# A change to a kernel

A Trainium2 kernel in raw Bass. Each change is traced through the code before it is run; then its result is given, and at the end why.

## The inputs

From the reference program:

~~~python
D_MODEL = 1024
BATCH = 1
SEQ = 512
DEPTH = 2
GRID_W = 64
CTX_LEN = 256
N_MIXERS = 2
EPS = 1e-6
NEG_INF = -1e30
GLA_HEADS = 4
GLA_DK = D_MODEL // 2
GLA_DV = D_MODEL
GLA_HK = GLA_DK // GLA_HEADS
GLA_HV = GLA_DV // GLA_HEADS
GLA_GATE_RANK = 16
GLA_GATE_NORM = 16.0
GLA_CHUNK = 64
GLA_IN = 2 * GLA_DK + 2 * GLA_DV + 2 * GLA_GATE_RANK
SWA_HEADS = 16
SWA_KV_HEADS = 2
SWA_HD = 64
SWA_WINDOW = 128
SWA_BLOCK = 128
SWA_Q = SWA_HEADS * SWA_HD
SWA_KV = SWA_KV_HEADS * SWA_HD
SWA_QKV = SWA_Q + 2 * SWA_KV
ROPE_THETA = 10000.0
FFN_HIDDEN = ((8 * D_MODEL + 3 * 256 - 1) // (3 * 256)) * 256
kernel_name = "hybrid_gla_swa_sink_prefix_dit"
f32 = jnp.float32
_drawn_inputs = setup_inputs
def setup_inputs(seed: int = 0) -> dict:
    key = jax.random.key(seed)
    ks = jax.random.split(key, 20)
    n_gla = (DEPTH + 1) // 2
    n_swa = DEPTH // 2
    D = D_MODEL
    def nrm(k, shape, s):
        return jax.random.normal(k, shape, f32) * s
    return {
        "x": nrm(ks[0], (BATCH, SEQ, D), 1.0),
        "c": nrm(ks[1], (BATCH, D), 1.0),
        "ctx": nrm(ks[2], (BATCH, CTX_LEN, D), 1.0),
        "c_ctx": nrm(ks[3], (D,), 1.0),
        "w_ada": nrm(ks[4], (DEPTH, D, 6 * D), 0.5 * D ** -0.5),
        "b_ada": nrm(ks[5], (DEPTH, 6 * D), 0.01),
        "norm_mix": 1.0 + nrm(ks[6], (DEPTH, D), 0.02),
        "norm_ffn": 1.0 + nrm(ks[7], (DEPTH, D), 0.02),
        "gla_w_in": nrm(ks[8], (n_gla, D, GLA_IN), D ** -0.5),
        "gla_w_gate_up": nrm(ks[9], (n_gla, 2, GLA_GATE_RANK, GLA_DK), GLA_GATE_RANK ** -0.5),
        "gla_b_gate_up": nrm(ks[10], (n_gla, 2, GLA_DK), 0.1),
        "gla_w_o": nrm(ks[11], (n_gla, GLA_DV, D), GLA_DV ** -0.5),
        "gla_o_norm": 1.0 + nrm(ks[12], (n_gla, GLA_HV), 0.02),
        "swa_w_qkv": nrm(ks[13], (n_swa, D, SWA_QKV), D ** -0.5),
        "swa_b_qkv": nrm(ks[14], (n_swa, SWA_QKV), 0.01),
        "swa_w_o": nrm(ks[15], (n_swa, SWA_Q, D), SWA_Q ** -0.5),
        "swa_sinks": nrm(ks[16], (n_swa, SWA_HEADS), 0.5),
        "ffn_w_in": nrm(ks[17], (DEPTH, D, 2 * FFN_HIDDEN), D ** -0.5),
        "ffn_w_out": nrm(ks[18], (DEPTH, FFN_HIDDEN, D), FFN_HIDDEN ** -0.5),
        "norm_final": 1.0 + nrm(ks[19], (D,), 0.02),
    }
def setup_inputs(seed=0):
    import zlib
    import numpy as np
    out = dict(_drawn_inputs(seed))
    spreads = {}
    factors = {'b_ada': 3.748,
     'norm_mix': 6.835,
     'norm_ffn': 6.624,
     'gla_b_gate_up': 6.378,
     'gla_o_norm': 8.0,
     'swa_b_qkv': 37.402,
     'swa_sinks': 8.0,
     'norm_final': 8.071}
    for name, (base, spread) in spreads.items():
        noise = np.random.default_rng([zlib.crc32(name.encode()), seed]).standard_normal(out[name].shape)
        drawn = base * np.exp(spread * noise) if base else spread * noise
        out[name] = __import__('jax').numpy.asarray(drawn.astype(out[name].dtype))
    for name, factor in factors.items():
        out[name] = (out[name] * factor).astype(out[name].dtype)
    return out
~~~

## The kernel

This version passes the check below. Parts that the changes do not touch are left out, as marked.

~~~python
import concourse.bass as bass
import numpy as np
from concourse import mybir
from concourse.alu_op_type import AluOpType as ALU
F32 = mybir.dt.float32
F32R = mybir.dt.float32r
BF16 = mybir.dt.bfloat16
I32 = mybir.dt.int32
U8 = mybir.dt.uint8
ACT = mybir.ActivationFunctionType
AX = mybir.AxisListType
P = 128
D = 1024
DC = D // P
# ... lines 15 to 17 left out
CTX, LAT = (0, LC), (LC, T)
# ... lines 19 to 28 left out
QK0, V0, R0, GO0, F0 = 0, 4, 8, 12, 16
FFN_SLABS = FC + 4 * len(PARTS)
PARTS0 = [(0, 4), (4, 4), (8, 4), (12, 3), (15, 3), (18, 4)]
HT = T // 2
SEVEN, IN0, OUT0, UNIT_AT = {}, {}, {}, {}
for part_, (f_, fc_) in enumerate(PARTS0):
    n_ = F0 + f_ + 4 * part_
    for j_ in range(fc_):
# ... lines 37 to 43 stand in the diff
        if part_ < 3 or part_ < 5 and e_ % 2 == 0:
            UNIT_AT[n_ + fc_ + e_] = 12 + len(UNIT_AT)
assert len(UNIT_AT) == 28
KV0 = F0 + FC + 4 * len(PARTS0)
Q0 = KV0 + 1
SO0 = Q0 + 4
F1 = SO0 + 4
N_SLABS = F1 + FFN_SLABS
N_UNITS = 2 * 6 * D // 256 - 8
R_SLOTS = GO0 - R0
V_BADA, V_NMIX, V_NFFN, V_NFIN, V_BG, V_ON, V_BQ, V_C, V_CC = 0, 96, 112, 128, 136, 144, 146, 156, 164
NVEC = 172
def trunk(nc, x, c, ctx_in, c_ctx, w_ada, b_ada, norm_mix, norm_ffn, gla_w_in, gla_w_gate_up, gla_b_gate_up,
# ... lines 57 to 83 left out
    ADA = W + 4 * SLAB
    ada_w = at("ada_w", ADA, [P, DC, 256])
# ... lines 86 to 101 left out
    TM = A + 2 * DC * ROW
# ... lines 103 to 109 left out
    ada_pre.append(ada_w)
# ... lines 111 to 114 left out
    c_pre = at("c_pre", TM + 41984, [P, DC, 32])
# ... lines 116 to 145 left out
    u_acc = [at(f"u_acc{j}", TM + o, [P, 2, 256]) for j, o in enumerate((32768, 37504))]
# ... lines 147 to 165 left out
    vec = small("vec", [P, NVEC])
    mods = small("mods", [P, 96, 2])
# ... lines 168 to 182 left out
    den = small("den", [P, 4])
# ... lines 184 to 205 left out
    ada_done, row_ok, turned, mod_ok = sem("ada_done"), sem("row_ok"), sem("turned"), sem("mod_ok")
# ... lines 207 to 214 left out
    bw_done, br_ok, ua_ok = sems("bw_done", "br_ok", "ua_ok")
    ul_ok, up_ok, or_ok = sems("ul_ok", "up_ok", "or_ok")
# ... lines 217 to 240 left out
    H_BASE = {0: 0, 1: 16, 2: 32, 3: 40}
    KV_EDGE, AMUL_BASE = 1, 5
    def raw_hi(e, ch, s):
        return rs_hi[:, ch, s[0] - LC:s[1] - LC] if e == 2 else h_hi[:, ch, s[0]:s[1]]
    def raw_lo(e, ch, s):
        return rs_lo[:, ch, s[0] - LC:s[1] - LC] if e == 2 else h_lo[:, ch, s[0]:s[1]]
    def has_unit(n):
# ... lines 248 to 256 stand in the diff
        return (24 if 4 <= a < 8 else 8 if 8 <= a < 12 else 16) + 2 * a
    FREE_BEFORE = {9: 8, 10: 9, 11: 10, 12: 11}
    PRE = (0, 4, 1, 5, 2, 6, 3, 7)
    def raw_of(n):
        if n == Q0 + 1:
            return ada_w
        if Q0 + 1 < n < SO0:
# ... lines 264 to 324 left out
    def _(sp):
        def load_slab(n, i, pieces, kc=8):
            if n == QK0 + 2:
                sp.wait_ge(whi_ok, 1)
            elif Q0 < n < SO0:
                if n == Q0 + 1:
                    sp.wait_ge(ada_done, N_UNITS)
# ... lines 332 to 338 left out
        def cols(w, c0, kc=8, r0=0):
            def pieces(s):
                m = kc // 2
                for a, b in ((0, m), (m, kc)):
# ... lines 343 to 351 left out
        def load_unit(a, i=0):
            if a == 0:
                sp.wait_ge(pre_done, 7)
            else:
                sp.wait_ge(ada_done, a + i)
            if a == 8:
                sp.wait_ge(inter_done, 2 * STEPS * GH)
            l, e = (0, unit_cols(a) // 2) if a < 16 else (1, a - 16)
            sp.dma_start(ada_w[:, :, :], w_ada[l][:, bass.ds((e + i) * 256, 256)].rearrange("(k p) n -> p k n", p=P))\
# ... lines 361 to 403 left out
        for n in range(V0, R0 + 4):
# ... lines 405 to 410 left out
        def ffn(l, n0):
            n = n0
            for f0, fc in PARTS:
                j0 = 0
                for pairs in ((1, 1, 1, 1), (4,), (2, 1))[PARTS.index((f0, fc))]:
# ... lines 416 to 420 left out
                n += fc
                with sp.Fori(0, 2) as i:
                    for e in range(2):
                        load_slab(n + e, i, cols(ffn_w_out[l], i * 512 + e * 256, fc, f0 * P))
                n += 4
        for n in range(F0, KV0):
            if n in IN0:
                load_slab(n, 0, gate_up(ffn_w_in[0], IN0[n]))
            else:
                part, e, fc = OUT0[n]
                load_slab(n, 0, cols(ffn_w_out[0], e * 256, fc, PARTS0[part][0] * P))
            if n in UNIT_AT:
                load_unit(UNIT_AT[n])
# ... lines 434 to 462 left out
    def _(pool):
        ready = [0]
        def step(ins):
            ready[0] += 1
            ins.then_inc(const_ok, 1)
            pool.wait_ge(const_ok, ready[0])
# ... lines 469 to 484 left out
        assert ready[0] == N_CONST, ready[0]
# ... lines 486 to 500 left out
        for ch in range(DC - 1):
            pool.wait_ge(x_ok, X_BASE["ffn1"] + ch + 1)
            pool.tensor_scalar(y_fin[:, ch, :], xT[:, ch, LC:T], vec[:, V_NFIN + ch:V_NFIN + ch + 1], None, ALU.mult)\
                .then_inc(yf_ok, 1)
    @block.tensor
    def _(pe):
        def mm(o, w, r, start, stop, skip=False):
            return pe.matmul(o, w, r, start=start, stop=stop, skip_group_check=skip)
        def slab(n, i, rhs, segs, kc=8, before={}, k_wait=None, turns=None, by_chunk=False, sums=None, between=None,
             joint=False):
            s = n % 2
            b0 = slab_banks(n)
            pe.wait_ge(wlo_ok, w_no(n) + 2 * i)
            if n in FREE_BEFORE:
                m = FREE_BEFORE[n]
                pe.wait_ge(out_free[m % 2], m // 2 + 1)
            if n >= 2:
                pe.wait_ge(out_free[s], n // 2 + i)
            passes = [((0,), segs), ((1,), segs)] if by_chunk else [((0, 1), segs)] if joint or len(segs) == 1 else \
                [((0, 1), (LAT,)), ((0, 1), (CTX,))]
            for z, (chunks, sgs) in enumerate(passes):
                for k in range(kc):
                    if (z, k) in before:
                        before[z, k]()
                    if z == 0 and k == 2 and turns is not None:
                        unit_turn(turns, 2 * i)
                    if z == len(passes) - 1 and k == kc - 1 and sums is not None:
                        unit_sum(sums, 2 * i)
                    if k_wait and z == 0:
                        k_wait(k)
                    x_hi, x_lo = rhs(k)
                    for sg in reversed(sgs):
                        for ch in chunks:
                            blk = slice(ch * P, (ch + 1) * P)
                            for j, (w, r) in enumerate(((hi_of(n), x_hi), (hi_of(n), x_lo), (w_lo[s], x_hi))):
                                last = mm(seg(b0, ch, sg), w[:, k, blk], r(sg), start=(k == 0 and j == 0 and
                                          not (sg == CTX and ch == 1)), stop=(k == kc - 1 and j == 2),
                                          skip=(sg == CTX))
                if chunks == (0,):
                    last.then_inc(front_done, 1)
                    if between is not None:
                        between()
            last.then_inc(slab_done, 1)
        def h_in(k):
# ... lines 545 to 547 left out
        def a4_in(k):
# ... lines 549 to 553 left out
        def unit(a, i=0):
            pe.wait_ge(mod_ok, a + 1 + i)
            pe.wait_ge(in_unit, 16 * (a + 1) + i * 16)
            for k in range(DC):
                g = 32 * (k % 4)
                last = mm(ps[g:g + 32, 6 * 512:6 * 512 + 256], c_pre[:, k, :], ada_w[:, k, :], k < 4, k >= 4)
            last.then_inc(ada_done, 1)
        def unit_sum(a, i=0):
            pe.wait_ge(mod_ok, a + 1 + i)
            pe.wait_ge(ada_done, a + 1 + i)
            u = u_acc[u_set(a)][:, :, :].rearrange("p m (e n) -> p (m e) n", n=P)
            for g in range(4):
                last = mm(bank(7, 0, P)[32 * g:32 * g + 32, :], ones[:, 0:32], u[:, :, 32 * g:32 * g + 32], True, True)
            last.then_inc(turned, 1)
        def unit_turn(a, i=0):
            pe.wait_ge(row_ok, a - V0 + 1 + i)
            for e in range(2):
                last = mm(bank(6, 2 * e, 2), u_row[:, e * P:(e + 1) * P], sel[:, :], True, True)
            last.then_inc(turned, 1)
# ... lines 573 to 582 left out
        def pre_unit(q):
# ... lines 584 to 586 left out
            for k in range(DC):
                last = mm(pre_rows(q)[32 * (k % 4):32 * (k % 4) + 32, :], c_pre[:, k, :], ada_pre[q][:, k, :],
# ... lines 589 to 671 left out
        def first_slab(n, e, segs, turn=None):
            s, b0 = n % 2, slab_banks(n)
            m = stats_no[0]
            stats_no[0] += 1
            tiles = range(TILES) if len(segs) == 2 else range(2, TILES)
            pe.wait_ge(wlo_ok, w_no(n))
            pe.wait_ge(out_free[s], n // 2)
            for k in range(DC):
                if k == 2 and turn is not None:
                    unit_turn(turn)
                if k == 3:
                    if turn is not None:
                        pe.wait_ge(mod_ok, turn + 2)
                    statistics(m, tiles)
                if k == 4:
                    spread(m, tiles)
                if k == 6:
                    pe.wait_ge(rbs_ok, e + 1)
                    pe.wait_ge(sh_ok, 2 * e + 2)
                    for j, w in enumerate((w_hi, w_lo)):
                        for c_ in range(DC):
                            g = 32 * (c_ % 4)
                            last = mm(bank(7, 0, 256)[g:g + 32, :], sh_c[:, c_, :], w[s][:, c_, :].bitcast(F32),
                                      j == 0 and c_ < 4, j == 1 and c_ >= 4)
                    last.then_inc(bw_done, 1)
                pe.wait_ge(rl_ok, 8 * e + k + 1)
                for sg in reversed(segs):
                    for ch in range(2):
                        blk = slice(ch * P, (ch + 1) * P)
                        for j, (w, r) in enumerate(((w_hi, raw_hi), (w_hi, raw_lo), (w_lo, raw_hi))):
                            last = mm(seg(b0, ch, sg), w[s][:, k, blk], r(e, k, sg), start=(k == 0 and j == 0 and
                                      not (sg == CTX and ch == 1)), stop=(k == DC - 1 and j == 2), skip=(sg == CTX))
                last.then_inc(kf_done, 1)
            pe.wait_ge(br_ok, e + 1)
            for ch in range(2):
                last = mm(bank(7, 2 * ch, 2), b_row[:, ch * P:(ch + 1) * P], sel[:, :], True, True)
            last.then_inc(slab_done, 1)
        def h_wait(l, per):
            return lambda k: pe.wait_ge(h_ok, H_BASE[l] + per * (k + 1))
        BOTH = (CTX, LAT)
        slab(QK0 + 2, 0, h_in, BOTH, before={(0, 1): lambda: unit_sum(0), (1, 5): lambda: unit_sum(1)})
        slab(QK0 + 3, 0, h_in, BOTH, before={(1, 2): lambda: unit_sum(2)})
        pe.wait_ge(gwl_ok, 1)
        pe.wait_ge(mod_ok, V0)
        for k in range(DC):
            for sg in reversed(BOTH):
# ... lines 718 to 721 left out
        def gate_pre(h, d):
            for sg in BOTH:
# ... lines 724 to 726 left out
        for n in range(V0, V0 + 4):
# ... lines 728 to 730 left out
            for t in range(TILES):
                if t == 1 and n > V0:
                    unit_turn(n - 1)
                if t == 2 and n == V0:
                    pe.wait_ge(gl_ok, 1)
                    unit_sum(n - 1)
                if t == 2 + int(n == V0):
                    pe.wait_ge(mod_ok, n + 1)
                    gate_pre((n - V0) // 2, (n - V0) % 2)
# ... lines 740 to 745 left out
            pe.wait_ge(za_ok, n - V0 + 1)
            unit(n)
# ... lines 748 to 751 left out
        def fill(h, k, ch):
# ... lines 753 to 758 left out
            for sg in reversed(BOTH):
# ... lines 760 to 772 left out
        def scores_in(h):
            pe.wait_ge(qd_ok, 2 * h + 2)
            pe.wait_ge(ki_ok, 2 * h + 2)
            if h == 0:
                pe.wait_ge(out_free[1], V0 // 2 + 2)
# ... lines 778 to 813 left out
        for h in range(GH):
# ... lines 815 to 820 left out
            if h == 0:
                unit_turn(R0 - 1)
# ... lines 823 to 833 left out
            if h == 0:
                pe.wait_ge(mod_ok, R0 + 1)
# ... lines 836 to 863 left out
        for n in range(GO0, F0):
# ... lines 865 to 868 left out
                pe.wait_ge(f1_ok, GH)
            slab(n, 0, go_in, BOTH, joint=first, before={(0, 1): lambda: tail_stats(3, 6), (0, 3): lambda: spread(4, range(TILES))}
                 if first else {}, k_wait=(lambda k: pe.wait_ge(go_ok, k + 1)) if first else None,
                 turns=unit_of(n) - 1 if n > GO0 else None)
            unit(unit_of(n))
        def ffn(l, n0, segs, per):
            n, done = n0, l * FC
# ... lines 876 to 882 stand in the diff
                    for e in range(2):
                        slab(m + e, i, h_in, segs)
                if after:
                    for e in range(2):
                        m = n + fc - 2 + e
                        slab(m, 0, h_in, segs)
                n += fc
                done += fc
                def ready(k, done=done, fc=fc):
                    if k in (0, fc - 1):
                        pe.wait_ge(a_ok, done - (k == 0))
                with pe.Fori(0, 2 - int(l == 1 and after)) as i:
                    for e in range(2):
                        slab(n + e, i, a_in, segs, kc=fc, k_wait=ready)
                if l == 1 and after:
                    slab(n + 2, 0, a_in, segs, kc=fc)
                    slab(n + 3, 0, a_in, segs, kc=fc, by_chunk=True, between=early_result)
                n += 4
        def product(n, j):
# ... lines 902 to 909 left out
                pe.wait_ge(g_ok, q + 1)
            pe.wait_ge(fl_ok, 7 * q + j + 1)
            o = bank(slab_banks(n) + (0, 1, 2, 0, 1, 0, 2)[j], 0, HT)
            low = form_from(n, j, w_lo, t_lo)
            x_hi, x_lo = token_form(j)
            for k in range(4):
                for i, (w, x) in enumerate(((form_hi[j], x_hi), (form_hi[j], x_lo), (low, x_hi))):
# ... lines 917 to 939 stand in the diff
                pe.wait_ge(vt_ok, 1)
            slab(n, 0, h_in, (LAT,), k_wait=h_wait(2, 1) if n == Q0 else None, by_chunk=n > Q0)
            if n == Q0:
                pe.wait_ge(vb_ok, 1)
                for t in range(TILES):
                    f = 6 * 512 + 256 + t * P
                    last = pe.transpose(ps[:, f:f + P], vT[:, t * P:(t + 1) * P], ident[:, :])
# ... lines 947 to 977 left out
        def turn(p):
# ... lines 979 to 997 left out
        def weighted(u, half):
            b, g, m = u // 4, (u // 2) % 2, u % 2
            tiles = tiles_of(b)
            if half == 0:
# ... lines 1002 to 1005 left out
            for j in (range(2), range(2, len(tiles)))[half]:
# ... lines 1007 to 1010 left out
            if half == 1:
# ... lines 1012 to 1036 left out
        for p in range(NS // 2 + 3):
# ... lines 1038 to 1040 left out
            if 1 <= p <= NS // 2:
                turn(p - 1)
# ... lines 1043 to 1048 left out
        for n in range(SO0 + 1, F1):
            slab(n, 0, so_in, (LAT,))
# ... lines 1051 to 1080 left out
    def _(act):
        def split(n, i=0, kc=8):
# ... lines 1083 to 1086 left out
            act.activation(hi_of(n)[:, 0:kc, :], raw_of(n)[:, 0:kc, :], ACT.Copy).then_inc(whi_ok, 1)
        def unit_row(a, i=0):
            act.wait_ge(ada_done, a + 1 + i)
            act.activation(u_row[:, :], bank(6, 0, 256), ACT.Copy).then_inc(row_ok, 1)
# ... lines 1091 to 1113 left out
        def modulate(l, e, segs, sh, c0, c1):
            for ch in range(c0, c1):
                if e < 2:
                    act.wait_ge(kf_done, 8 * e + ch + 1)
                for s in segs:
                    m = H_BASE[l] + ch * len(segs) + segs.index(s)
                    act.wait_ge(t_ok, m + 1)
                    act.activation(h_hi[:, ch, s[0]:s[1]], scaled_t[ch % 2][:, s[0]:s[1]], ACT.Identity,
                                   bias=mods[:, sh + ch, int(s == CTX):int(s == CTX) + 1]).then_inc(hh_ok, 1)
                if l == 1:
                    for s in segs:
                        last = act.activation(h_full[:, ch, s[0]:s[1]], scaled_t[ch % 2][:, s[0]:s[1]], ACT.Identity,
                                              bias=mods[:, sh + ch, int(s == CTX):int(s == CTX) + 1])
# ... lines 1127 to 1139 left out
        act.activation(c_pre[:, :, 0], vec[:, V_C:V_C + 8], ACT.Silu)
        act.activation(c_pre[:, :, 1], vec[:, V_CC:V_CC + 8], ACT.Silu).then_inc(c_ok, 1)
# ... lines 1142 to 1144 left out
        def modulate_in(ch):
            for s in (CTX, LAT):
                act.wait_ge(t_ok, 2 * ch + int(s == LAT) + 1)
                act.activation(h_hi[:, ch, s[0]:s[1]], tmp[ch % 2][:, s[0]:s[1]], ACT.Identity,
                               bias=mods[:, ch, int(s == CTX):int(s == CTX) + 1]).then_inc(hh_ok, 1)
# ... lines 1150 to 1169 left out
        BOTH = (CTX, LAT)
        def qk_out(n):
            act.wait_ge(slab_done, n + 1)
            for ch in range(2):
                for s in BOTH:
# ... lines 1175 to 1191 left out
        def gate_in(h, d):
# ... lines 1193 to 1196 left out
            act.activation(tmp[d][:, :], S67, ACT.Abs, bias=vec[:, V_BG + g:V_BG + g + 1]).then_inc(zb_ok, 1)
# ... lines 1198 to 1215 left out
        for n in range(V0, V0 + 4):
            split(n + 1)
            h, d = (n - V0) // 2, (n - V0) % 2
# ... lines 1219 to 1222 left out
            unit_row(n)
# ... lines 1224 to 1289 left out
        for n in range(GO0, F0):
# ... lines 1291 to 1293 left out
            unit_row(unit_of(n))
            for ch in range(2):
                raw_high("gla", 0, 2 * (n - GO0) + ch, BOTH)
        def ffn(l, n0, segs):
# ... lines 1298 to 1322 left out
            def up(n, i, u, fu, kc, ahead=True):
                if ahead:
                    split(n + 1, i, kc)
# ... lines 1326 to 1333 left out
            for part, (f0, fc) in enumerate(PARTS):
# ... lines 1335 to 1339 left out
                with act.Fori(0, fc // 2 - last_pair - lead) as i:
                    for e in range(2):
                        up(m + e, i, u + 2 * lead, i * 2 + 2 * lead + e, 8)
                if last_pair:
                    for e in range(2):
                        m = n + fc - 2 + e
                        up(m, 0, u, fc - 2 + e, 8 if e == 0 else PARTS[2][1])
                n += fc
                u += fc
# ... lines 1349 to 1352 left out
                else:
                    for e in range(4):
                        if n + e + 1 < N_SLABS:
                            split(n + e + 1, 0, fc if e < 3 else 8)
# ... lines 1357 to 1364 left out
        def up0(n, u):
            s = n % 2
            act.wait_ge(slab_done, n + 1)
            for sg in BOTH:
# ... lines 1369 to 1411 left out
        modulate(1, 0, BOTH, sh, 0, 2)
        bias_row(0)
        modulate(1, 0, BOTH, sh, 2, 6)
        act.wait_ge(bz_ok, 1)
        act.wait_ge(zg_ok, 1)
        for sg in BOTH:
# ... lines 1418 to 1420 left out
        modulate(1, 0, BOTH, sh, 6, 8)
        split(n + 2)
        act.wait_ge(zp_ok, 1)
        act.activation(a4_hi[:, 0, :], tmp[2][:, :], ACT.Copy).then_inc(ah_ok, 1)
        h_sum_high(0)
        h_sum_high(1)
        up0(F0 + 1, 1)
        high0(F0 + 1, 1)
# ... lines 1429 to 1436 stand in the diff
                if head:
                    form_high(n, 3)
                    if n == F0 + 3:
                        h_sum_high(2)
                        high0(F0 + 2, 2)
                    form_high(n, 4)
                part_sum(n, 0)
                if n == F0 + 3:
                    h_sum_high(3)
                if head:
                    form_high(n, 5)
                    form_high(n, 6)
                if after:
                    form_high(n + 1, 0)
# ... lines 1451 to 1456 stand in the diff
                part_sum(n, 2)
                if after:
                    form_high(n + 1, 3)
                    form_high(n + 1, 4)
                else:
                    split(n + 1, 0, OUT0[n + 1][2])
                part_sum(n, 3)
# ... lines 1464 to 1468 left out
                high7(n)
            else:
                part, e, fc = OUT0[n]
                if e < 3:
                    split(n + 1, 0, fc)
                elif part < 5:
                    for j in range(3):
# ... lines 1476 to 1481 stand in the diff
                    for ch in range(2):
                        raw_high("ffn0", KV_EDGE, 2 * e + ch, BOTH)
        deviation(6, D)
        spread_out(6, 0)
        split(Q0)
        modulate(2, KV_EDGE, (LAT,), 48, 0, 2)
        bias_row(KV_EDGE)
# ... lines 1489 to 1494 left out
        for s in BOTH:
# ... lines 1496 to 1499 left out
        for s in BOTH:
# ... lines 1501 to 1503 left out
        def raw_q(f):
# ... lines 1505 to 1515 left out
            act.activation(q_rot[sw_set(f)][:, :], seg(slab_banks(n), f % 2, LAT), ACT.Identity,
                           bias=vec[:, V_BQ + f:V_BQ + f + 1]).then_inc(y_ok, 1)
# ... lines 1518 to 1543 left out
        act.activation(den[:, 0:1], eps_t[:, 0:1], ACT.Exp)
# ... lines 1545 to 1572 left out
        def exponent(i):
# ... lines 1574 to 1578 left out
            act.activation(pr[i % 4][:, 0:nk + 1], ps[:, sb:sb + nk + 1], ACT.Exp,
                           bias=neg_max[:, i % 4:i % 4 + 1], scale=HD ** -0.5, accum_out=den[:, i % 4:i % 4 + 1])\
# ... lines 1581 to 1615 left out
    def _(dve):
        def split(n, i=0, kc=8):
            s = n % 2
            dve.wait_ge(whi_ok, w_no(n) + 2 * i)
            dve.tensor_tensor(w_lo[s][:, 0:kc, :], raw_of(n)[:, 0:kc, :], hi_of(n)[:, 0:kc, :].bitcast(F32),
                              ALU.subtract).then_inc(wlo_ok, 1)
        def sum_square(stage, ch, a, last):
# ... lines 1623 to 1626 left out
            else:
                dve.wait_ge(sum_ok, m - DC)
                dve.tensor_tensor(ssq[:, a:T], ssq[:, a:T], sq[ch % 2][:, a:T], ALU.add).then_inc(sum_ok, 1)
# ... lines 1630 to 1635 left out
        def scale_rows(sc, nw):
            dve.scalar_tensor_tensor(amul[:, :, :], mods[:, sc:sc + 8, :], 1.0, v3(vec[:, nw:nw + 8], 2),
                                     ALU.add, ALU.mult).then_inc(amul_ok, 1)
# ... lines 1639 to 1646 left out
        def shifts(e, sh):
            dve.memset(sh_c[:, :, :], 0.0).then_inc(sh_ok, 1)
            dve.wait_ge(sh_ok, 2 * e + 1)
            dve.tensor_copy(sh_c[:, :, 0:2], mods[:, sh:sh + 8, :]).then_inc(sh_ok, 1)
        def normal(l, e, segs, sh, c0, c1, lead=None):
# ... lines 1652 to 1663 left out
            for j, (ch, s) in enumerate(items):
# ... lines 1665 to 1668 left out
                dve.scalar_tensor_tensor(h_lo[:, ch, s[0]:s[1]], scaled_t[ch % 2][:, s[0]:s[1]],
                                         mods[:, sh + ch, c_:c_ + 1], h_hi[:, ch, s[0]:s[1]].bitcast(F32),
                                         ALU.add, ALU.subtract).then_inc(h_ok, 1)
                if j == 0 and lead is not None:
                    lead()
        def store_unit(a, i=0):
            dve.wait_ge(turned, a + 2 + i)
            e = unit_cols(a) + i * 2
            dve.tensor_tensor(mods[:, bass.ds(e, 2), :], bank(6, 0, 4).rearrange("p (e m) -> p e m", m=2),
                              v3(vec[:, bass.ds(V_BADA + e, 2)], 2), ALU.add).then_inc(mod_ok, 1)
        def store_sum(a, i=0):
# ... lines 1680 to 1704 stand in the diff
        def residual(n, i, segs, gate, d0, mark):
            s = n % 2
            dve.wait_ge(slab_done, n + 1 + 2 * i)
            for ch in range(2):
                for sg in segs:
                    xs = xT[:, bass.ds(d0 + ch, 1), sg[0]:sg[1]].rearrange("p o t -> p (o t)")
                    last = dve.scalar_tensor_tensor(xs, seg(slab_banks(n), ch, sg),
                                                    mods[:, bass.ds(gate + d0 + ch, 1), int(sg == CTX)],
                                                    xs, ALU.mult, ALU.add)
                if mark and ch == 0:
                    last.then_inc(x_ok, 1)
            if mark:
                last.then_inc(x_ok, 1)
                dve.wait_ge(x_ok, mark(n))
                dve.sem_inc(out_free[s], 1)
            else:
# ... lines 1721 to 1726 stand in the diff
        for ch in range(DC):
            dve.wait_ge(xt_done, ch + 1)
            f = (ch % 2) * 1024 + 256
            dve.tensor_copy(xT[:, ch, 0:LC], ps[:, f:f + LC]).then_inc(xc_ok, 1)
        for ch in range(DC):
            dve.wait_ge(xt_done, DC + ch + 1)
            f = (ch % 2) * 1024 + 256 + LC
            dve.tensor_copy(xT[:, ch, LC:T], ps[:, f:f + LX]).then_inc(x_ok, 1)
            if ch == 3:
                dve.wait_ge(vtp_done, 1)
                dve.tensor_copy(vec[:, :], bank(7, 0, NVEC)).then_inc(vec_ok, 1)
        inverse(0)
        def pre_store(q):
# ... lines 1740 to 1744 left out
            dve.tensor_tensor(mods[:, e:e + 2, :], bank(6 + q % 2, 0, 4).rearrange("p (e m) -> p e m", m=2),
                              v3(vec[:, e:e + 2], 2), ALU.add).then_inc(mod_ok if q == 7 else px_ok, 1)
        def scales(j):
            dve.wait_ge(px_ok, 2 * j + 2) if j < 3 else dve.wait_ge(mod_ok, 1)
            e = 2 * j
            dve.scalar_tensor_tensor(amul[:, e:e + 2, :], mods[:, DC + e:DC + e + 2, :], 1.0,
                                     v3(vec[:, V_NMIX + e:V_NMIX + e + 2], 2), ALU.add, ALU.mult).then_inc(amul_ok, 1)
# ... lines 1752 to 1760 left out
        def low_in(ch):
            for c_, s in ((1, CTX), (0, LAT)):
                dve.wait_ge(hh_ok, 2 * ch + 2 - c_)
                dve.scalar_tensor_tensor(h_lo[:, ch, s[0]:s[1]], tmp[ch % 2][:, s[0]:s[1]], mods[:, ch, c_:c_ + 1],
                                         h_hi[:, ch, s[0]:s[1]].bitcast(F32), ALU.add, ALU.subtract).then_inc(h_ok, 1)
# ... lines 1766 to 1796 left out
        dve.tensor_scalar(nbg[:, :], vec[:, V_BG:V_BG + 2 * GH], -1.0, None, ALU.mult)
# ... lines 1798 to 1808 left out
        dve.scalar_tensor_tensor(sink_t[:, :], sink_p[1][:, :], ident[0:3, 1:2], sink_t[:, :], ALU.mult, ALU.add)\
           .then_inc(sink_ok, 1)
        dve.wait_ge(sink_ok, 8)
        dve.scalar_tensor_tensor(sink3[0:3, :], sink_p[2][:, :], ident[0:3, 2:3], sink_t[:, :], ALU.mult, ALU.add)\
           .then_inc(sink_ok, 1)
        BOTH = (CTX, LAT)
        dve.wait_ge(h_ok, 16)
        dve.memset(g_raw[:, :], 0.0).then_inc(gw_ok, 1)
        dve.tensor_reduce(r8[:, :], ident[:, :].rearrange("p (g c) -> p g c", c=RANK), AX.X, ALU.add).then_inc(lows_ok, 1)
        dve.wait_ge(lows_ok, 1)
        dve.scalar_tensor_tensor(lows[:, :], r8[:, 1:3], -1.0, r8[:, 5:7], ALU.mult, ALU.subtract).then_inc(lows_ok, 1)
        dve.tensor_reduce(every[0][:, :], ident[:, :].rearrange("p (g n) -> p n g", n=32), AX.X, ALU.add).then_inc(or_ok, 1)
        unit_acc(0)
        split(QK0 + 2)
        store_sum(0)
        unit_acc(1)
        split(QK0 + 3)
        store_sum(1)
        unit_acc(2)
# ... lines 1828 to 1832 left out
        dve.scalar_tensor_tensor(g_up[:, :], g_up[:, :].bitcast(F32), lows[0:112, 1:2], g_raw[:, :], ALU.mult, ALU.add)\
           .then_inc(gwl_ok, 1)
        store_sum(2)
        unit_acc(3)
        dve.wait_ge(glh_ok, 1)
        dve.scalar_tensor_tensor(g_low[:, :], g_low[:, :].bitcast(F32), lows[0:112, 0:1], S67[0:112, :], ALU.mult, ALU.add)\
           .then_inc(gl_ok, 1)
        store_sum(3)
        def logs(h, d):
# ... lines 1842 to 1848 left out
            dve.tensor_tensor_scan(tmp[d][:, way], resets[:, :], tmp[2 + d][:, way], 0.0, ALU.mult, ALU.add)\
# ... lines 1850 to 1858 left out
            if d == 0:
                last = dve.tensor_tensor(dec[:, h % 2, 0:5], c3[:, 1:6, e], t3[:, 0:5, P - 1], ALU.add)
            else:
                dve.tensor_tensor(dec[:, h % 2, 5:10], c3[:, 0:5, e], t3[:, 1:6, 0], ALU.add)
                last = dve.tensor_tensor(dec[:, h % 2, 10:11], c3[:, 5:6, e], t3[:, 0:1, 0], ALU.add)
# ... lines 1864 to 1876 left out
        for n in range(V0, V0 + 4):
            split(n + 1)
            h, b0 = n - V0, slab_banks(n)
# ... lines 1880 to 1885 left out
            store_unit(n)
# ... lines 1887 to 1895 left out
        def state(h, s):
            for d in range(2):
# ... lines 1898 to 1903 left out
                else:
                    dve.wait_ge(s_ok, m - 1)
                    j = dec_col(s, d)
                    dve.scalar_tensor_tensor(U[:, d, :], U[:, d, :], dec[:, h % 2, j:j + 1], bank(6 + d, 0, GV),
                                             ALU.mult, ALU.add).then_inc(u_ok, 1)
        def out_sum(h):
# ... lines 1910 to 1915 left out
            dve.tensor_tensor(qd_f[h % 2][:, :], qd_f[h % 2][:, :], ki_f[h % 2][:, :], ALU.add).then_inc(ssq_ok, 1)
        def out_scale(h):
            dve.wait_ge(bc_done, 2 + h)
            dve.wait_ge(f1_ok, h + 1)
            for v in range(2):
                dve.scalar_tensor_tensor(r_act[:, v, :], r_act[:, v, :], vec[:, V_ON + v:V_ON + v + 1],
# ... lines 1922 to 1957 left out
        def plain(n, stage, d0, gate, segs, unit):
# ... lines 1959 to 1962 left out
            if unit:
                store_unit(unit_of(n))
        def last_pair_out(n):
            b0, g = slab_banks(n), 48 + 40
            for ch, done in ((0, lambda: dve.wait_ge(front_done, 4)), (1, lambda: dve.wait_ge(slab_done, n + 1))):
                done()
                dve.scalar_tensor_tensor(xT[:, 6 + ch, LC:T], seg(b0, ch, LAT), mods[:, g + 6 + ch, 0:1],
                                         xT[:, 6 + ch, LC:T], ALU.mult, ALU.add).then_inc(x_ok, 1)
# ... lines 1971 to 1976 left out
            dve.tensor_scalar(y_fin[:, 7, :], xT[:, 7, LC:T], vec[:, V_NFIN + 7:V_NFIN + 8], None, ALU.mult)\
               .then_inc(yz_ok, 1)
        dve.wait_ge(go_ok, 2 * GH)
        dve.tensor_reduce(every[1][:, :], ident[:, :].rearrange("p (g n) -> p n g", n=32), AX.X, ALU.add).then_inc(or_ok, 1)
        scale_rows(32, V_NFFN)
        for n in range(GO0, F0):
            split(n + 1)
            plain(n, "gla", 2 * (n - GO0), 16, BOTH, False)
            raw_low(0, 2 * (n - GO0), BOTH)
            store_unit(unit_of(n))
            if n == F0 - 1:
                dve.wait_ge(mod_ok, U1 + 1)
                shifts(0, 24)
            raw_low(0, 2 * (n - GO0) + 1, BOTH)
        def ffn(l, m, n0, segs):
            a = segs[0][0]
            n, u = n0, l * FC
            def first(n, sh):
                s = n % 2
                if l == 1:
                    shifts(2, sh)
                inverse(m, a // P)
# ... lines 1999 to 2018 left out
                for sg in segs:
                    c_ = int(sg == CTX)
                    last = dve.scalar_tensor_tensor(tmp[2 + s][:, sg[0]:sg[1]], tmp[2 + s][:, sg[0]:sg[1]],
                                                    bz[:, 1, c_:c_ + 1], tmp[s][:, sg[0]:sg[1]], ALU.add, ALU.mult)
# ... lines 2023 to 2026 left out
            def up(n, i, u, fu, kc, ahead=True):
                if ahead:
                    split(n + 1, i, kc)
# ... lines 2030 to 2039 left out
            for part, (f0, fc) in enumerate(PARTS):
# ... lines 2041 to 2044 left out
                with dve.Fori(0, fc // 2 - last_pair - lead) as i:
# ... lines 2046 to 2048 left out
                if last_pair:
                    for e in range(2):
                        m = n + fc - 2 + e
                        up(m, 0, u + fc - 2 + e, fc - 2 + e, 8 if e == 0 else PARTS[2][1])
                n += fc
                u += fc
# ... lines 2055 to 2059 left out
                else:
                    if l == 0:
                        scale_rows(48 + 8, V_NMIX + 8)
                    for e in range(4):
                        if n + e + 1 < N_SLABS:
                            split(n + e + 1, 0, fc if e < 3 else 8)
# ... lines 2066 to 2073 left out
        def up0(n, u):
            s = n % 2
            dve.wait_ge(sg_ok, u + 1)
            for sg in BOTH:
# ... lines 2078 to 2103 left out
        def h_sum_low(i):
            dve.wait_ge(sf_ok, i + 1)
            at_ = ((1, 1), (0, 0), (0, 1), (1, 0))[i]
            hi = (h_sums_hi[:, 0, :, :], h_sums_hi[:, 1, :, :], quarter(h_lo, 1, 0), quarter(h_hi, 1, 0))[i]
            dve.tensor_tensor(quarter(h_sums_lo, *at_), quarter(h_full, *at_), hi.bitcast(F32), ALU.subtract)\
               .then_inc(sl_ok, 1)
        def gate_sum_one(n):
# ... lines 2111 to 2113 left out
            dve.tensor_tensor(tmp[s][:, 0:HT], bank(b0 + 2, 0, HT), tmp[s][:, 0:HT], ALU.add).then_inc(g_ok, 1)
        def up_sum_one(n):
# ... lines 2116 to 2118 left out
            dve.tensor_tensor(tmp[2 + s][:, 0:HT], bank(b0 + 1, 0, HT), tmp[2 + s][:, 0:HT], ALU.add)
        def up_sum_two(n):
            q, s = SEVEN[n], n % 2
            dve.wait_ge(sn_ok, 4 * q + 4)
            dve.tensor_tensor(tmp[2 + s][:, HT:T], tmp[s][:, HT:T], tmp[2 + s][:, HT:T], ALU.add)
        def gate_sum_two(n):
            s, b0 = n % 2, slab_banks(n)
            dve.wait_ge(slab_done, n + 1)
            dve.tensor_tensor(tmp[s][:, HT:T], bank(b0 + 2, 0, HT), tmp[s][:, HT:T], ALU.add).then_inc(out_free[s], 1)
# ... lines 2128 to 2133 left out
        normal(1, 0, BOTH, sh, 0, 1)
        split(n + 1)
        normal(1, 0, BOTH, sh, 1, 6)
        dve.wait_ge(slab_done, n + 1)
        dve.tensor_copy(bz[:, :, :], bank(7, 0, 4).rearrange("p (c m) -> p c m", m=2)).then_inc(bz_ok, 1)
        for sg in BOTH:
            last = dve.tensor_tensor(tmp[0][:, sg[0]:sg[1]], seg(0, 0, sg), rb[:, sg[0]:sg[1]], ALU.mult)
        last.then_inc(zg_ok, 1)
        for sg in BOTH:
            last = dve.tensor_tensor(tmp[2][:, sg[0]:sg[1]], seg(0, 1, sg), rb[:, sg[0]:sg[1]], ALU.mult)
        last.then_inc(out_free[0], 1)
        normal(1, 0, BOTH, sh, 6, 8)
# ... lines 2146 to 2148 left out
        for sg in BOTH:
            c_ = int(sg == CTX)
            last = dve.scalar_tensor_tensor(tmp[2][:, sg[0]:sg[1]], tmp[2][:, sg[0]:sg[1]], bz[:, 1, c_:c_ + 1],
                                            tmp[0][:, sg[0]:sg[1]], ALU.add, ALU.mult)
# ... lines 2153 to 2155 left out
        dve.tensor_tensor(quarter(h_full, 1, 1), quarter(h_full, 1, 0), quarter(h_full, 1, 1), ALU.add).then_inc(sm_ok, 1)
# ... lines 2157 to 2163 left out
           .then_inc(sm_ok, 1)
        h_sum_low(0)
        h_sum_low(1)
        up0(F0 + 1, 1)
        low0(F0 + 1)
        form_sum(F0 + 3, 0)
        form_low(F0 + 3, 0)
        form_sum(F0 + 3, 1)
# ... lines 2172 to 2181 stand in the diff
                    form_low(n, 3)
                    form_sum(n, 3)
                    if n == F0 + 3:
                        h_sum_low(2)
                        low0(F0 + 2)
                    form_low(n, 4)
                    if n == F0 + 3:
                        h_sum_low(3)
                    form_low(n, 5)
                    form_low(n, 6)
                if after:
# ... lines 2193 to 2219 stand in the diff
                times_gate(n)
# ... lines 2221 to 2232 stand in the diff
                    form_sum(n + 1, 0)
                    form_low(n + 1, 0)
                    form_sum(n + 1, 1)
                    form_sum(n + 1, 2)
# ... lines 2237 to 2242 stand in the diff
                        form_low(n + 1, 2)
                else:
                    plain(n, "ffn0", 2 * e, 40, BOTH, False)
                    for ch in range(2):
                        raw_low(KV_EDGE, 2 * e + ch, BOTH)
        def times_cos(y):
            dve.tensor_tensor(y, y, cosT[:, :], ALU.mult)
        def times_sin(sw):
            dve.tensor_tensor(sw[:, :], sw[:, :], sinT[:, :], ALU.mult).then_inc(yc_ok, 1)
        def halves(f, y, sw):
            dve.wait_ge(yc_ok, f + 1)
            dve.tensor_tensor(y, y, sw[:, :], ALU.add).then_inc(yr_ok, 1)
# ... lines 2255 to 2257 left out
        def q_sum(f):
            dve.wait_ge(yc_ok, f + 2)
            dve.tensor_tensor(q_rot[sw_set(f)][:, :], q_tmp[:, 2 * f, :], q_sw[sw_set(f)][:, :], ALU.add)\
# ... lines 2261 to 2270 left out
        dve.tensor_tensor(bz[:, :, :], bank(7, 0, 4).rearrange("p (c m) -> p c m", m=2),
                          v3(vec[:, V_BQ + 8:V_BQ + 10], 2), ALU.add).then_inc(bz_ok, 1)
        for ch, dst in ((0, y_rot), (1, vT)):
            for sg in BOTH:
# ... lines 2275 to 2339 left out
        def maxima(i):
# ... lines 2341 to 2343 left out
            dve.tensor_reduce(row_max[:, i % 4:i % 4 + 1], ps[:, b0:b0 + nk + 1], AX.X, ALU.max).then_inc(mx_ok, 1)
# ... lines 2345 to 2347 left out
        def inverse_of(i):
# ... lines 2349 to 2352 left out
            dve.reciprocal(rden[:, i % 4:i % 4 + 1], den[:, i % 4:i % 4 + 1]).then_inc(rd_ok, 1)
# ... lines 2354 to 2436 left out
~~~

## The check

Each version is built for the chip and then run in the instruction-level simulator with its race detector on. The run must end, and the outputs must be finite and agree with the reference within bounds. A version can fail by a data race, a semaphore race, a deadlock, NaN or inf, wrong values, a read of memory that it has not written, or a refusal by the build. The simulator fills memory that was never written with NaN and refuses most reads of bytes that still belong to an earlier tile. The race detector takes semaphore waits and drains, with what follows from them, as order. Queue order serves between TensorE's matmuls and transposes, except in the row-tile case below; on another engine it does not order a compute instruction's write after an earlier compute instruction's read, whatever the distance. It also counts as data races, when nothing orders them, two engines on one PSUM bank and 32-partition quadrant, reads included; two matmuls from different row tiles of one tiling mode into one bank and quadrant; and two Pool instructions in which different Q7 cores both read or both write the same 16 partitions, the cores being counted from each operand's start partition. A wait on an engine's compute instruction covers its earlier compute instructions. Most reads of SBUF or PSUM bytes last written under another tensor's name are refused, padding included.

## Change 1, to the kernel above

~~~diff
--- before.py
+++ after.py
@@ -37,7 +37,7 @@
         IN0[n_ + j_] = f_ + j_
         if f_ + j_ >= 3:
             SEVEN[n_ + j_] = f_ + j_ - 3
-        if part_ == 0 and j_ == 3 or 0 < part_ < 5 and j_ >= fc_ - 2 or part_ == 5 and j_ > 0:
+        if part_ == 0 and j_ >= 2 or part_ == 1 or 1 < part_ < 5 and j_ >= fc_ - 2:
             UNIT_AT[n_ + j_] = 12 + len(UNIT_AT)
     for e_ in range(4):
         OUT0[n_ + fc_ + e_] = (part_, e_, fc_)
@@ -248,9 +248,11 @@
         return n < R0 or GO0 <= n < F0
     def unit_of(n):
         return n if n < R0 else n - R_SLOTS
-    U1 = F0 - R_SLOTS
+    U1 = 24
     def sum_no(a):
         return a if a < V0 else a - U1 + V0
+    def acc_base(a):
+        return 15 * min(sum_no(a), V0) + 7 * max(sum_no(a) - V0, 0)
     def u_set(a):
         return int(a >= U1)
     def unit_cols(a):
@@ -876,7 +878,7 @@
             for part, (f0, fc) in enumerate(PARTS):
                 lead, after = int(part == 0), int(part == 2)
                 if lead:
-                    first_slab(n, 2 * l, segs, turn=U1 - 1 if l == 0 else None)
+                    first_slab(n, 2 * l, segs)
                     slab(n + 1, 0, h_in, segs, k_wait=h_wait(2 * l + 1, per), joint=True)
                 m = n + 2 * lead
                 with pe.Fori(0, fc // 2 - lead - after) as i:
@@ -917,23 +919,33 @@
                     last = mm(o, w[:, k, :], x[:, k, :], start=(k == 0 and i == 0 and j in (0, 1, 2, 6)),
                               stop=(k == 3 and i == 2), skip=True)
             last.then_inc(pd_ok if j < 6 else slab_done, 1)
-        first_slab(F0, 0, BOTH, turn=U1 - 1)
+        first_slab(F0, 0, BOTH, turn=11)
         slab(F0 + 1, 0, h_in, BOTH, k_wait=h_wait(1, 2), joint=True)
-        slab(F0 + 2, 0, h_in, BOTH)
+        slab(F0 + 2, 0, h_in, BOTH, before={(0, 2): lambda: unit(12), (1, 5): lambda: unit_turn(12)})
         for n in range(F0 + 3, KV0):
+            now, old = UNIT_AT.get(n, 0), UNIT_AT.get(n - 1, 0)
             if n in SEVEN:
                 for j in range(7):
                     product(n, j)
-                    if j == 1 and n - 1 in UNIT_AT:
-                        unit_sum(UNIT_AT[n - 1])
+                    if j == 1 and old >= U1:
+                        unit_sum(old)
+                    if j == 1 and 0 < now < U1:
+                        unit(now)
+                    if j == 4 and 0 < now < U1:
+                        unit_turn(now)
             else:
                 part, e, fc = OUT0[n]
                 done = PARTS0[part][0] + fc
                 def ready(k, done=done, fc=fc):
                     if k in (0, fc - 1):
                         pe.wait_ge(a_ok, done - (k == 0))
-                slab(n, 0, a4_in, BOTH, kc=fc, k_wait=ready,
-                     before={(0, 1): lambda: unit_sum(UNIT_AT[n - 1])} if n - 1 in UNIT_AT else {})
+                at_ = {}
+                if old >= U1:
+                    at_[0, 1] = lambda: unit_sum(old)
+                if 0 < now < U1:
+                    at_[0, 2] = lambda: unit(now)
+                    at_[1, fc - 1] = lambda: unit_turn(now)
+                slab(n, 0, a4_in, BOTH, kc=fc, k_wait=ready, before=at_)
         first_slab(KV0, KV_EDGE, BOTH)
         for n in range(Q0, Q0 + 4):
             if n == Q0 + 3:
@@ -1429,8 +1441,10 @@
         form_high(F0 + 3, 0)
         form_high(F0 + 3, 1)
         form_high(F0 + 3, 2)
+        unit_row(12)
         up0(F0 + 2, 2)
         for n in range(F0 + 3, KV0):
+            now = UNIT_AT.get(n, 0)
             if n in SEVEN:
                 after = n + 1 in SEVEN
                 head = n - 1 not in SEVEN
@@ -1451,6 +1465,8 @@
                 part_sum(n, 1)
                 if after:
                     form_high(n + 1, 1)
+                if 0 < now < U1:
+                    unit_row(now)
                 gate_one(n)
                 if after:
                     form_high(n + 1, 2)
@@ -1476,6 +1492,8 @@
                         form_high(n + 1, j)
                 else:
                     split(n + 1)
+                if 0 < now < U1:
+                    unit_row(now)
                 if part == 5:
                     for ch in range(2):
                         squares("ffn0", 2 * e + ch, 0)
@@ -1680,25 +1698,42 @@
             dve.wait_ge(turned, a + 2 + i)
             dve.wait_ge(or_ok, u_set(a) + 1)
             part = u_acc[u_set(a)][:, 0, 0:P].rearrange("p (c n) -> p c n", n=32)
+            e = unit_cols(a) + i * 2
             dve.tensor_tensor(part, bank(7, 0, P).rearrange("p (c n) -> p c n", n=32),
                               every[u_set(a)][:, :].rearrange("p (o n) -> p o n", o=1).to_broadcast([P, 4, 32]), ALU.mult)\
                .then_inc(up_ok, 1)
             dve.wait_ge(up_ok, 2 * sum_no(a) + 1 + i * 2)
+            if a >= U1:
+                both = u_acc[1][:, 0, 0:P].rearrange("p (m e n) -> p e m n", m=2, e=2)
+                dve.tensor_reduce(den[:, 0:2], both, AX.XY, ALU.add).then_inc(up_ok, 1)
+                dve.wait_ge(up_ok, 2 * sum_no(a) + 2)
+                dve.tensor_tensor(mods[:, e:e + 2, 0], den[:, 0:2], vec[:, V_BADA + e:V_BADA + e + 2], ALU.add)\
+                   .then_inc(mod_ok, 1)
+                return
             dve.tensor_reduce(den[:, :], part, AX.X, ALU.add).then_inc(up_ok, 1)
             dve.wait_ge(up_ok, 2 * sum_no(a) + 2 + i * 2)
-            e = unit_cols(a) + i * 2
             dve.tensor_tensor(mods[:, bass.ds(e, 2), :], den[:, :].rearrange("p (m e) -> p e m", m=2),
                               v3(vec[:, bass.ds(V_BADA + e, 2)], 2), ALU.add).then_inc(mod_ok, 1)
         def unit_acc(a, i=0):
             dve.wait_ge(in_unit, 16 * (a + 1) + i * 16)
             acc = u_acc[u_set(a)]
+            if a >= U1:
+                for k in range(DC):
+                    half = acc[:, k % 2, :]
+                    if k < 2:
+                        last = dve.tensor_scalar(half, ada_w[:, k, :], c_pre[:, k, 0:1], None, ALU.mult)
+                    else:
+                        dve.wait_ge(ua_ok, acc_base(a) + k - 1)
+                        last = dve.scalar_tensor_tensor(half, ada_w[:, k, :], c_pre[:, k, 0:1], half, ALU.mult, ALU.add)
+                    last.then_inc(ua_ok if k < DC - 1 else ada_done, 1)
+                return
             for k in range(DC):
                 for m in range(2):
                     j = 2 * k + m
                     if k == 0:
                         last = dve.tensor_scalar(acc[:, m, :], ada_w[:, 0, :], c_pre[:, 0, m:m + 1], None, ALU.mult)
                     else:
-                        dve.wait_ge(ua_ok, 15 * sum_no(a) + j - 1 + i * 15)
+                        dve.wait_ge(ua_ok, acc_base(a) + j - 1)
                         last = dve.scalar_tensor_tensor(acc[:, m, :], ada_w[:, k, :], c_pre[:, k, m:m + 1],
                                                         acc[:, m, :], ALU.mult, ALU.add)
                     last.then_inc(ua_ok if j < 15 else ada_done, 1)
@@ -1721,6 +1756,7 @@
                 last.then_inc(out_free[s], 1)
         dve.wait_ge(const_ok, N_CONST)
         dve.memset(c_pre[:, :, :], 0.0).then_inc(c_zero, 1)
+        dve.memset(mods[:, 64:96, 1], 0.0)
         dve.memset(resets[:, :], 1.0).then_inc(resets_ok, 1)
         dve.wait_ge(resets_ok, 1)
         dve.memset(resets[:, 0:T:P], 0.0)
@@ -2172,10 +2208,10 @@
         form_sum(F0 + 3, 2)
         form_low(F0 + 3, 1)
         form_low(F0 + 3, 2)
+        store_unit(12)
         up0(F0 + 2, 2)
         for n in range(F0 + 3, KV0):
-            a_ = UNIT_AT.get(n)
-            last_a = UNIT_AT.get(n - 1)
+            now, old = UNIT_AT.get(n, 0), UNIT_AT.get(n - 1, 0)
             if n in SEVEN:
                 after = n + 1 in SEVEN
                 if n - 1 not in SEVEN:
@@ -2193,27 +2229,29 @@
                     form_sum(n + 1, 0)
                     form_low(n + 1, 0)
                 gate_sum_one(n)
-                if last_a is not None:
-                    store_sum(last_a)
+                if old >= U1:
+                    store_sum(old)
                 if after:
                     form_sum(n + 1, 1)
                     form_sum(n + 1, 2)
                     form_low(n + 1, 1)
                     form_low(n + 1, 2)
                     up_sum_one(n)
-                    if a_ is not None:
-                        unit_acc(a_)
+                    if now >= U1:
+                        unit_acc(now)
                     form_low(n + 1, 3)
                     form_sum(n + 1, 3)
                     up_sum_two(n)
                     form_low(n + 1, 4)
                     form_low(n + 1, 5)
                 else:
-                    if a_ is not None:
-                        unit_acc(a_)
+                    if now >= U1:
+                        unit_acc(now)
                     up_sum_one(n)
                     split(n + 1, 0, OUT0[n + 1][2])
                     up_sum_two(n)
+                if 0 < now < U1:
+                    store_unit(now)
                 gate_sum_two(n)
                 if after:
                     form_low(n + 1, 6)
@@ -2221,12 +2259,12 @@
                 low0(n)
             else:
                 part, e, fc = OUT0[n]
-                if last_a is not None:
-                    store_sum(last_a)
+                if old >= U1:
+                    store_sum(old)
                 if part == 5 and e == 0:
                     scale_rows(48 + 8, V_NMIX + 8)
-                if a_ is not None:
-                    unit_acc(a_)
+                if now >= U1:
+                    unit_acc(now)
                 if e < 3:
                     split(n + 1, 0, fc)
                 elif part < 5:
@@ -2237,6 +2275,8 @@
                     form_low(n + 1, 1)
                 else:
                     split(n + 1)
+                if 0 < now < U1:
+                    store_unit(now)
                 if part < 5:
                     residual(n, 0, BOTH, 40, 2 * e, None)
                     if e == 3:
~~~

### Trace

1. The hunks in order.
- `UNIT_AT` condition: which first-half slabs of ffn0 carry a w_ada unit.
- `U1 = 24` (it was `F0 - R_SLOTS`) and the new `acc_base`: these set `sum_no`, `u_set` and every other use of `U1`.
- PE `ffn`: drops `turn` from `first_slab`.
- PE ffn0: `turn=11`; `unit(12)` and `unit_turn(12)` in slab F0+2; `unit`/`unit_turn` (bank 6, `ada_done`, `turned`) or `unit_sum` (bank 7) per slab.
- ACT: `unit_row` calls (bank 6, `u_row`, `row_ok`), three places.
- DVE `store_sum` and `unit_acc`: a branch for a >= U1 on one column, touching `u_acc[1]`, `den`, `mods`, `up_ok`, `ua_ok`.
- DVE start: `memset(mods[:, 64:96, 1], 0.0)`.
- DVE ffn0: `store_unit` calls, and guards by `now` and `old`.

2. Does `assert len(UNIT_AT) == 28` hold? First-half slabs: part 0 gives j=2,3 (2), part 1 gives 4, parts 2, 3 and 4 give 2 each (6), part 5 gives none, so 12. Output slabs: parts 0 to 2 give 12, parts 3 and 4 give 2 each, so 16. 12+16 = 28, and the build goes on.
Slab numbers with F0 = 16: n=18→12, 19→13, 20..23→14..17, 24..27→18..21, 28→22, 29→23, 30→24, up to 52→39.

3. Which mods columns do the units feed? `unit_cols(12)` = 16+24 = 40, and unit 15 gives 46. The ffn0 gate 40..47 is read by `residual(n, 0, BOTH, 40, 2 * e, None)` from n=20. Unit 12 is stored in slab 18, 13 in 19, 14 in 20, 15 in 21, against first reads at 20, 21, 22, 23. Is the DVE read ordered after the DVE write? Residual 22 waits `slab_done` 23. PE reached that after `unit(15)` in slab 21, whose `pe.wait_ge(mod_ok, a + 1 + i)` asks for 16, the count after unit 14. That closes it.

4. The single-column form starts at unit 24, `unit_cols(24)` = 64. Columns 64..95 are layer 1's mix gate, ffn shift, scale and gate, used on LAT only. `scale_rows` and `shifts` read both columns, and the second is zeroed by the new memset. That memset precedes `dve.wait_ge(resets_ok, 1)` on a later DVE instruction, so it is covered. Units 16..23 (48..63), which CTX needs, keep both columns.

5. `unit_acc` for a >= 24: `acc_base(24)` = 15*4 + 0 = 60, the total units 0..3 leave in `ua_ok`. k=0 and k=1 write halves 0 and 1 unwaited, on different bytes. k=2 waits 61 (k=0 done) and k=3 waits 62. k=7 waits 66 and increments `ada_done`; seven `ua_ok` increments match the factor 7. Closed.

6. `store_sum(24)`: `sum_no` = 4, so it waits `up_ok` 9 after 8 earlier ones, then 10. The view `p (m e n) -> p e m n` of 128 columns has n=32. Reducing m and n adds even-k and odd-k halves into `den[:, 0:2]`, then the bias is added. Shapes [P,2] agree. The reduction is finished by the wait for 10 before `u_acc[1]` is rewritten.

7. Row path counts: `unit_turn(12)` waits `row_ok` 12-4+1 = 9. Units 4..11 gave 8 rows and `unit_row(12)` gives the ninth. `store_unit(12)` waits `turned` 14, and `unit_turn(12)` is the 14th. `u_row`'s address is in left-out lines, so its life in ffn0 cannot be settled there.

8. `unit(12)` in slab F0+2 waits `mod_ok` 13, which needs `store_unit(11)`, from DVE's loop over GO0..F0-1. Does DVE get out of that loop? The loop is printed and no hunk touches it:
`store_unit(unit_of(n))`
`if n == F0 - 1:`
`    dve.wait_ge(mod_ok, U1 + 1)`
`    shifts(0, 24)`
At n=15, `unit_of(15)` = 15-4 = 11. With the old U1 = 12 the wait asked for 13: one from `pre_store(7)` plus twelve units 0..11. With `U1 = 24` it asks for 25.

9. Who could raise `mod_ok` to 25? Its printed increments are `pre_store` at q==7, `store_unit`, and `store_sum` in both branches, all issued by `dve`. The counts confirm the numbering: `unit(a)` asks a+1 before unit a, so after unit 11 the value is 13. The missing twelve are units 12..23, whose `store_unit(now)` calls stand in DVE's ffn0 section, behind this wait on the same queue. The DVE queue is strict FIFO by the Trainium skill's page on TensorE, and the wait precedes those instructions in its stream. DVE stays at 13 < 25 for ever.

10. Can another engine get by? PE's `unit(12)` could be issued in principle, but `first_slab(F0, ...)` at k==6 waits `sh_ok`, `2 * e + 2` = 2, which only `shifts(0, 24)` gives, and it stands after the stuck wait. PE stops in slab F0, ACT and the output follow. No increment loop escapes.

11. Remaining places, briefly. SP's `load_unit(13)` waits `ada_done` 13 from PE's slab 18 and load 19 is issued before it, so no second cycle appears. `turn=11` was correctly turned into a literal, and PE's wait there is `turn + 2` = 13. Only the DVE use of `U1` as "end of the units before ffn0" was left to the new meaning.

12. Ranking: the wait of step 8 is met before any new ffn0 access, and holds on every schedule. The new arithmetic, banks and counts that could be formed close, and the unseen address of `u_row` matters only later. The forecast is a hang: DVE waits for `mod_ok` 25 with 13 reached, and the remaining increments are its own later instructions.

Verdict before the run: it deadlocks (chance of passing: 3 in 100).

### Result

The version deadlocked.

~~~text
DeadlockException: Deadlock detected!
simulate(): machine quiescent with 56 timeline(s) still parked — deadlock:
  core 0 I-10501: parked on SemWait { wait: SyncWait { sync_type: semaphore, id: 148, ant_name: Some("bc_done"), wait_mode: sem_ge_imm, wait_value: Some(6), wait_reg: None }, receive_overhead_ns: 8 }
  core 0 I-13042: parked on SemWait { wait: SyncWait { sync_type: semaphore, id: 126, ant_name: Some("mod_ok"), wait_mode: sem_ge_imm, wait_value: Some(25), wait_reg: None }, receive_overhead_ns: 7 }
  core 0 I-307: parked on SemWait { wait: SyncWait { sync_type: semaphore, id: 120, ant_name: Some("slab_done"), wait_mode: sem_ge_imm, wait_value: Some(17), wait_reg: None }, receive_overhead_ns: 0 }
  core 0 I-3719: parked on SemWait { wait: SyncWait { sync_type: semaphore, id: 147, ant_name: Some("rs_ok"), wait_mode: sem_ge_imm, wait_value: Some(6), wait_reg: None }, receive_overhead_ns: 29 }
[cut]
~~~

## Trying a fix

Step 8 found it. `dve.wait_ge(mod_ok, U1 + 1)` is the message's I-13042, parked for 25 with only 13 reachable; the `slab_done` 17 wait is slab F0, stopped behind `shifts(0, 24)`. The wait needs units 0 to 11 only, while `U1 = 24` must stay for `u_set` and `sum_no`.

~~~diff
--- before.py
+++ after.py
@@ -2022,5 +2022,5 @@
             store_unit(unit_of(n))
             if n == F0 - 1:
-                dve.wait_ge(mod_ok, U1 + 1)
+                dve.wait_ge(mod_ok, unit_of(n) + 2)
                 shifts(0, 24)
             raw_low(0, 2 * (n - GO0) + 1, BOTH)
~~~

At n = 15, `unit_of(n) + 2` is 13, the count after `store_unit(11)` just above, so `shifts(0, 24)` runs and slab F0 can end. Columns 24..31 come from units 8..11, so nothing later is needed. The moved units then run for the first time: the likely risks are the address of `u_row` and the left-out waits around `form_high` and `part_sum`. The printed counts of `row_ok`, `turned` and `mod_ok` agree, which favours a pass. Chance of passing: 72 in 100.

The patched version passed the check.

The run confirms that a wait for `unit_of(n) + 2`, 13 at n = 15, ends the deadlock; that the address of `u_row` and the left-out waits hold up is shown for this run only, and the patched version was not run on a chip. The patch cures the fault: it keeps `U1 = 24` and every moved unit, gives up nothing of the change, and adds no wait. No other printed use of `U1` shows the same slip.

## Why change 1 failed

A wait cannot be met by increments that stand behind it on its own queue; that rests on the code's order and on the Trainium skill's TensorE page, which calls the VectorE queue strict FIFO. Before the change, `U1` was `F0 - R_SLOTS` = 16 - 4 = 12, at once the first unit of ffn0 and the first for `u_set(a)`, so one name served both. By the same rule a chip would hang too.

The trace in hindsight. The forecast was right, by the true cause; steps 8 and 9 decided it, and both hold, except that step 9 gives unit 12 a `store_unit(now)` call: the code stores it by `store_unit(12)`, which stands behind the wait as well. The pass of the patched version bears out the assert count of step 2, the `acc_base` and `up_ok` sums of steps 5 and 6, and the row path counts of step 7 in the simulator. Step 7 left the address of `u_row` open, and no fault showed there. Step 10 names the `sh_ok` wait at k == 6 as where PE stops; the message also parks a wait on `rs_ok` 6, whose engine is not shown, so PE's exact stopping point within slab F0 is not settled.

To carry over. When a change gives a constant a new meaning, such as `U1` moving from 12 to 24, recompute every wait that uses it, outside the hunks too, and check that the increments it needs do not depend on instructions that stand behind it on its own queue.
